# A change to a kernel

A Trainium2 kernel in Tile. Each change is traced through the code before it is run; then its result is given, and at the end why.

## The inputs

From the reference program:

~~~python
D_MODEL = 1024
BATCH = 1
SEQ = 512
DEPTH = 2
N_HEADS = 16
HEAD_DIM = D_MODEL // N_HEADS
D_FF = -(-8 * D_MODEL // (3 * 256)) * 256
N_A_LAYERS = DEPTH // 2
N_B_LAYERS = DEPTH - N_A_LAYERS
BLOCK = 128
ROPE_THETA = 10000.0
NORM_EPS = 1e-6
DILATED_BRANCHES = ((128, 1), (512, 4), (2048, 16))
DEPTH_2 = 1
HG_HEADS = 4
HG_KDIM = 128
HG_VDIM = 128
HG_KWIDTH = HG_HEADS * HG_KDIM
HG_WIDTH = HG_HEADS * HG_VDIM
DA_HEADS = 4
DA_HEAD_DIM = 64
DA_WIDTH = DA_HEADS * 2 * DA_HEAD_DIM
MIX_WIDTH = HG_WIDTH + DA_WIDTH
IN_SIZES = (HG_KWIDTH, HG_KWIDTH, HG_WIDTH, HG_WIDTH, DA_WIDTH, DA_WIDTH, DA_WIDTH)
IN_WIDTH = sum(IN_SIZES)
D_FF_2 = -(-8 * D_MODEL // (3 * 256)) * 256
CHUNK = 64
Q_BLOCK = 128
EPS = 1e-6
N_MOD = 6
_drawn_inputs = setup_inputs
def setup_inputs(seed=0):
    out = dict(first_inputs(seed))
    for name, value in second_inputs(seed + 1).items():
        if name != "x":
            out[name + "_2"] = value
    return out
def setup_inputs(seed=0):
    import zlib
    import numpy as np
    out = dict(_drawn_inputs(seed))
    spreads = {}
    factors = {'norm_mix': 3.272,
     'norm_kv': 8.0,
     'norm_ffn': 2.922,
     'norm_final': 2.708,
     'b_ada_2': 4.443,
     'norm1_w_2': 7.539,
     'hgrn_gnorm_w_2': 8.0,
     'diff_lambda_k1_2': 4.634,
     'diff_lambda_q2_2': 64.0,
     'diff_lambda_k2_2': 64.0,
     'diff_subln_w_2': 64.0,
     'norm2_w_2': 8.0,
     'final_norm_w_2': 7.678}
    for name, (base, spread) in spreads.items():
        noise = np.random.default_rng([zlib.crc32(name.encode()), seed]).standard_normal(out[name].shape)
        drawn = base * np.exp(spread * noise) if base else spread * noise
        out[name] = __import__('jax').numpy.asarray(drawn.astype(out[name].dtype))
    for name, factor in factors.items():
        out[name] = (out[name] * factor).astype(out[name].dtype)
    return out
~~~

## The kernel

This version passes the check below. Parts that the changes do not touch are left out, as marked.

~~~python
import math
from contextlib import ExitStack
import numpy as np
import concourse.bass as bass
import concourse.tile as tile
from concourse import mybir
from concourse._compat import with_exitstack
FT = mybir.dt.float32
FR = mybir.dt.float32r
U8 = mybir.dt.uint8
I32 = mybir.dt.int32
AF = mybir.ActivationFunctionType
OP = mybir.AluOpType
P = 128
T = 512
D = 1024
KT = 8
NTB = 4
FF = 2816
NF = FF // P
HALF = NF // 2
EPS = 1e-6
NEG = -1.0e30
UNIT = 16
LATE = 2
ORDER_IN = (("f", 0), ("va", 0), ("a", 0), ("f", 1), ("vh", 0), ("a", 1), ("va", 1), ("a", 2), ("f", 2), ("a", 3), ("f", 3),
            ("vh", 1), ("g", 0), ("g", 1), ("g", 2), ("g", 3))
ORDER2 = (4, 5, 0, 1, 6, 2, 7, 3)
LAT = 0.2
RAWBUFS = 2
QKBUFS = 2
VZBUFS = 2
AHEAD = 0.4
VEC = {}
_o = 0
for _n, _w in (("norm_mix0", 8), ("norm_mix1", 8), ("norm_kv", 8), ("norm_ffn0", 8), ("norm_ffn1", 8),
               ("norm_final", 8), ("norm1", 8), ("norm2", 8), ("final", 8), ("c", 8), ("b_ada", 48),
               ("gnorm", 1), ("subln", 1), ("lb", 8), ("lam", 256)):
    VEC[_n] = (_o, _w)
    _o += _w
NVEC = _o
CST = {"tri": 0, "nones": 1, "mask0": 2, "ident": 3}
def weight_plan():
    tiles = []
    gains = {}
    def gain(name, width, i0):
        for hu in range(i0 // 8, len(tiles) // 8):
            gains[hu] = (name, width)
    def form_a(name, m_list, nk=KT, k0=0, c0=0):
        for m in m_list:
            for k in range(nk):
                tiles.append((name, (k0 + k) * P, c0 + m * P))
    def form_b(name, c0):
        for k in range(KT):
            for j in range(4):
                tiles.append((name, k * P, c0 + j * P))
    def pair_k(name, ca, cb):
        for k in range(KT):
            for c in (ca, cb):
                tiles.append((name, k * P, c))
    def out_proj(name, order):
        for ks in (order[:KT - LATE], order[KT - LATE:]):
            for m in range(KT):
                for k in ks:
                    tiles.append((name, k * P, m * P))
    def ffn(g, u, d):
        for half in range(2):
            for f in range(half * HALF, (half + 1) * HALF):
                form_a(g, [f])
                form_a(u, [f])
            form_a(d, range(8), nk=HALF, k0=half * HALF)
    for p in range(8):
        if p:
            form_a("w_qkv_a", [p])
            form_a("w_qkv_a", [p], c0=D)
        else:
# ... lines 77 to 79 left out
    ffn("w_gate0", "w_up0", "w_down0")
    while len(tiles) % UNIT:
        tiles.append(None)
    for p in range(8):
        i = len(tiles)
# ... lines 85 to 92 left out
    for what, h in ORDER_IN:
        if what == "f":
            form_a("w_in_2", [h], c0=512)
            form_a("w_in_2", [h], c0=0)
        elif what == "a":
            form_a("w_in_2", [h], c0=2048)
            form_a("w_in_2", [h], c0=2560)
        elif what == "g":
            form_a("w_in_2", [h], c0=1536)
        else:
# ... lines 103 to 107 left out
PLAN, GAINS = weight_plan()
NTILES = len(PLAN)
NUNITS = -(-NTILES // UNIT)
LNEXP = "natural_log_exp_and_others"
SILU = "silu_and_others"
SIGMOID = "sigmoid_and_others"
TABLES = {AF.Exp: LNEXP, AF.Ln: LNEXP, AF.Silu: SILU, AF.Sigmoid: SIGMOID}
class Pool:
    def __init__(self, core, pool):
        self.core, self.pool, self.rings = core, pool, {}
    def tile(self, shape, dtype, name, bufs=1, tag=None):
        t = self.pool.tile(shape, dtype, name=name, tag=tag or name, bufs=bufs)
        ring = self.rings.setdefault(tag or name, [])
        ring.append(t.tensor.name)
        if len(ring) > bufs:
            self.core.inherit(t.tensor.name, ring[-1 - bufs])
        return t
class Core:
    def __init__(self, nc):
        self.nc = nc
        self.pe_t = 0.0
        self.act_t = 0.0
        self.dve_t = 0.0
        self.dma_t = 0.0
        self.flags = {}
        self.free = list(range(8))
        self.held = []
        self.threads = []
        self.spans = {}
        self.table = None
    def _span(self, ap):
        w = ap.ap[0][0]
        lo = ap.offset % w
        hi = lo + 1 + sum(s * (n - 1) for s, n in tuple(ap.ap)[1:])
        name = ap.tensor.name
        if ap.space == bass.MemoryType.PSUM:
            lo, hi = lo // 512 * 512, -(-hi // 512) * 512
        return name, lo, hi
    def inherit(self, name, old):
        t = [max(w, r) for _, _, w, r, _, _ in self.spans.pop(old, [])]
        if t:
            self.spans[name] = [(0, 1 << 30, 0.0, max(t), None, None)]
    def _ready(self, eng, outs, ins):
        t = 0.0
        for aps, write in ((outs, True), (ins, False)):
            for ap in aps:
                name, lo, hi = self._span(ap)
                psum = ap.space == bass.MemoryType.PSUM
                for a, b, w, r, we, re in self.spans.get(name, ()):
                    if a < hi and lo < b:
                        if we != eng:
                            t = max(t, w)
                        if (write or psum) and re != eng:
                            t = max(t, r)
        return t
    def _done(self, eng, outs, ins, t):
        for aps, write in ((ins, False), (outs, True)):
            for ap in aps:
                name, lo, hi = self._span(ap)
                kept = [e for e in self.spans.get(name, ()) if not (lo <= e[0] and e[1] <= hi and (write or e[4] is None
                                                                     and e[3] < t))]
                if not write:
                    kept = [e for e in kept if not (e[0] == lo and e[1] == hi and e[4] is None and e[5] == eng)]
                kept.append((lo, hi, t, 0.0, eng, None) if write else (lo, hi, 0.0, t, None, eng))
                self.spans[name] = kept
    def _run(self, eng, cost, outs, ins):
        t = max(getattr(self, eng), self._ready(eng, outs, ins)) + cost
        setattr(self, eng, t)
        self._done(eng, outs, ins, t + LAT)
        return t + LAT
    def mm(self, out, lhsT, rhs, start, stop, n=512, group=True):
        self.nc.tensor.matmul(out, lhsT, rhs, start=start, stop=stop, skip_group_check=not group)
        n = max(n, 16)
        cost = max(n / 600.0, 0.213) if rhs.dtype == FT else max(n / 2400.0, 0.105)
        return self._run("pe_t", cost + 0.003, [out], [lhsT, rhs])
    def tr(self, out, in_, ident):
        self.nc.tensor.transpose(out, in_, ident)
        return self._run("pe_t", 0.108, [out], [in_])
    def act(self, out, in_, func, n=512, **kw):
        need = TABLES.get(func)
        if need and need != self.table:
            self.preload(need)
        self.nc.scalar.activation(out, in_, func, **kw)
        aps = [kw[k] for k in ("scale", "bias") if k in kw and not isinstance(kw[k], float)]
        outs = [out] + ([kw["accum_out"]] if "accum_out" in kw else [])
        src = 0.05 if in_.space == bass.MemoryType.PSUM else 0.095
        return self._run("act_t", n / 1200.0 + src + (0.09 if aps else 0.0) + 0.09 * (len(outs) - 1), outs, [in_] + aps)
    def preload(self, name):
        if self.table == name:
            return
        self.table = name
        if name != SIGMOID:
            self.nc.scalar.preload_act_table_set(name)
        self.act_t = max(self.act_t, self.pe_t) + 1.28
    def _dve(self, n, rate, outs, ins):
        return self._run("dve_t", n / rate + 0.065 if n > 16 else 0.2, outs, ins)
    def tt(self, out, a, b, op, n=512):
        self.nc.vector.tensor_tensor(out, a, b, op)
        return self._dve(n, 960.0, [out], [a, b])
    def ts(self, out, a, s1, s2, op0, op1=None, n=512, fast=True):
        if op1 is None:
            self.nc.vector.tensor_scalar(out, a, s1, None, op0)
        else:
            self.nc.vector.tensor_scalar(out, a, s1, s2, op0, op1)
        aps = [x for x in (s1, s2) if x is not None and not isinstance(x, (int, float))]
        return self._dve(n + (125 if aps and n > 16 else 0), 1920.0 if fast else 960.0, [out], [a] + aps)
    def stt(self, out, a, s, b, op0, op1, n=512):
        self.nc.vector.scalar_tensor_tensor(out, a, s, b, op0, op1)
        return self._dve(n + (0 if isinstance(s, float) else 58), 960.0, [out],
                         [a, b] + ([] if isinstance(s, float) else [s]))
    def ttr(self, out, a, b, s, first, op0, op1, acc, n=512):
        self.nc.vector.tensor_tensor_reduce(out, a, b, s, first, op0, op1, acc)
        return self._dve(n, 960.0, [out, acc], [a, b])
    def where(self, out, mask, a, n=512):
        self.nc.vector.copy_predicated(out, mask, a)
        return self._dve(n, 960.0, [out], [a, mask, out])
    def recip(self, out, a):
        self.nc.vector.reciprocal(out, a)
        return self._dve(16, 960.0, [out], [a])
    def copy(self, out, a, n=512):
        self.nc.vector.tensor_copy(out, a)
        return self._dve(n, 960.0, [out], [a])
    def dma(self, out, a, kb, sbuf=False):
        self.nc.sync.dma_start(out, a)
        t = max(self.dma_t, self._ready("dma_t", [out], [a] if sbuf else []) + 1.4, self.pe_t + 1.4) + kb / 360.0
        self.dma_t = t
        self._done("dma_t", [out], [a] if sbuf else [], t + 1.6)
        return t + 1.6
    def now(self):
        return self.pe_t + LAT
    def there(self, *aps):
        t = self._ready("pe_t", (), aps)
        if t > self.pe_t:
            yield t
    def set(self, flag, t=0.0):
        self.flags[flag] = t
    def get(self, *flags):
        for f in flags:
            if f not in self.flags:
                yield f
        t = max(self.flags[f] for f in flags)
        if t > self.pe_t:
            yield t
    def alloc(self, n=1):
        if len(self.free) < n:
            yield lambda: len(self.free) >= n
        got, self.free = self.free[:n], self.free[n:]
        t = max((max(e[2], e[3]) for b in got for e in self.spans.get(self.psum, ()) if e[0] <= b * 512 < e[1]),
                default=0.0)
        if t > self.pe_t:
            yield t
        return got
    def reserve(self, banks):
        self.held = [b for b in banks if b not in self.free]
        self.free = [b for b in self.free if b not in banks]
    def release(self, banks):
        self.free += [b for b in banks if b not in self.held]
        self.held = [b for b in self.held if b not in banks]
    def spawn(self, gen, prio=10):
        th = [prio, len(self.threads), gen, None, 0.0]
        self.threads.append(th)
    def run(self, main):
        self.spawn(main, 1000)
        live = self.threads
        while live:
            ready = []
            for th in live:
                c = th[3]
                if c is None or (c in self.flags if isinstance(c, str) else c()):
                    ready.append(th)
            assert ready, ([(th[0], th[3]) for th in live], self.free)
            now = [th for th in ready if th[4] <= self.pe_t]
            if now:
                th = min(now, key=lambda q: (q[0], q[1]))
            else:
                th = min(ready, key=lambda q: q[4])
                self.pe_t = th[4]
            th[3], th[4] = None, 0.0
            try:
                r = next(th[2])
            except StopIteration:
                live.remove(th)
                continue
            if isinstance(r, (int, float)):
                th[4] = r
            else:
                th[3] = r
@with_exitstack
def kernel_body(ctx: ExitStack, tc, wst, wada, xT, vec, cst, rope, bias1, alibi, hmask, out):
    nc = tc.nc
    E = Core(nc)
    ctx.enter_context(tc.manual_schedule())
    persist = ctx.enter_context(tc.tile_pool(name="persist", bufs=1))
    wpool = Pool(E, ctx.enter_context(tc.tile_pool(name="wpool", bufs=1)))
    tmp = Pool(E, ctx.enter_context(tc.tile_pool(name="tmp", bufs=1)))
    psum = ctx.enter_context(tc.tile_pool(name="psum", bufs=1, space=bass.MemoryType.PSUM))
    ps = psum.tile([P, 8, 512], FT, name="ps")
    E.psum = ps.tensor.name
    h = persist.tile([P, KT, T], FT, name="h")
    xh = persist.tile([P, KT, T], FR, name="xh")
    xl = persist.tile([P, KT, T], FR, name="xl")
    vt = persist.tile([P, NVEC], FT, name="vt")
    ident = persist.tile([P, P], FT, name="ident")
    cr = persist.tile([P, 4, P], FR, name="cr")
    ones = persist.tile([P, 1], FT, name="ones")
    mod = persist.tile([P, 48], FT, name="mod")
    sc = persist.tile([P, KT], FT, name="sc")
    acc = persist.tile([P, T], FT, name="acc")
    acc2 = persist.tile([P, T], FT, name="acc2")
    rb = persist.tile([P, T], FT, name="rb")
    rc = persist.tile([P, 4, NTB], FT, name="rc")
    gv = persist.tile([P, 64], FT, name="gv")
    def V(name, k=0, n=1):
        o, _ = VEC[name]
        return vt[:, o + k:o + k + n]
    def C(name):
        return cr[:, CST[name], :]
    raw, half_hi, half_lo, pending = {}, {}, {}, {}
    state = {"loaded": 0, "prepped": 0, "i": 0}
    NHALF = -(-NTILES // 8)
    def load_unit(split=1):
        u = state["loaded"]
        t = wpool.tile([P, UNIT * P], FT, name="wraw", bufs=RAWBUFS)
        n = min(UNIT, NTILES - u * UNIT) * P
        s = n // split
        for i in range(split):
            E.dma(t[:, i * s:(i + 1) * s], wst[u, :, i * s:(i + 1) * s], s / 2)
        raw[u] = t
        state["loaded"] += 1
    def finish(hu):
        while pending[hu]:
            if pending[hu][0][0] > E.pe_t:
                yield pending[hu][0][0]
            else:
                lower(hu)
    def lower(hu):
        _, op, args, w = pending[hu].pop(0)
        op(*args, n=w)
    def prep_half(split=1):
        hu = state["prepped"]
        t0 = hu * 8
        u, b = divmod(hu, 2)
        n = min(8, NTILES - t0) * P
        src = raw[u][:, b * 1024:b * 1024 + n]
        hi = wpool.tile([P, 1024], FR, name="whi", bufs=3)
        lo = wpool.tile([P, 1024], FR, name="wlo", bufs=3)
        g = GAINS.get(hu)
        name, w = g or (None, n // split)
        todo = pending[hu] = []
        for i in range(n // w):
            c = slice(i * w, (i + 1) * w)
            if g:
                v = V(name, PLAN[t0 + i * (w // P)][1] // P)
                d = E.act(hi[:, c], src[:, c], AF.Copy, scale=v, n=w)
                todo.append((d, E.stt, (lo[:, c], src[:, c], v, hi[:, c].bitcast(FT), OP.mult, OP.subtract), w))
            else:
                d = E.act(hi[:, c], src[:, c], AF.Copy, n=w)
                todo.append((d, E.tt, (lo[:, c], src[:, c], hi[:, c].bitcast(FT), OP.subtract), w))
        E.spawn(finish(hu), 8)
        half_hi[hu], half_lo[hu] = hi, lo
        state["prepped"] += 1
    def wtile(i, n=1, look=2, top=NHALF - 1):
        hu = i // 8
        while state["prepped"] <= min(hu + look, top):
            while state["loaded"] <= min(state["prepped"] // 2 + RAWBUFS - 1, NUNITS - 1):
                load_unit()
            prep_half()
        while pending[hu]:
            lower(hu)
        o = (i % 8) * P
        return half_hi[hu][:, o:o + n * P], half_lo[hu][:, o:o + n * P]
    def take(n):
        i = state["i"]
        state["i"] += n
        return i
    def skip_to_unit():
        state["i"] = -(-state["i"] // UNIT) * UNIT
    HALVES = (slice(0, T // 2), slice(T // 2, T))
    FULL = slice(0, T)
    def xs(k):
        return xh[:, k, :], xl[:, k, :]
    def mm3(o, w, x, first, last, n=T):
        E.mm(o, w[0], x[0], first, False, n=n)
        E.mm(o, w[0], x[1], False, False, n=n)
        E.mm(o, w[1], x[0], False, last, n=n)
    def frees(flag):
        return lambda k: E.set(f"{flag}{k}", E.now())
    def gemm_a(bank, i0, x=xs, nk=KT, stride=1, look=2, top=NHALF - 1, cols=FULL, hook=None, need=None, ks=None):
        n = cols.stop - cols.start
        ks = ks or range(nk)
        for k in ks:
            if need:
                yield from E.get(f"{need}{k}")
            a, b = x(k)
            w = wtile(i0 + k * stride, look=look, top=top)
            yield from E.there(*w, a[:, cols], b[:, cols])
            mm3(ps[:, bank, cols], w, (a[:, cols], b[:, cols]), k == ks[0], k == ks[-1], n)
            if hook:
                hook(k)
            yield
    def gemm_two(banks, i0, hook=None, need=None, sk=1, sm=KT, halves=None):
        for t, cols in enumerate(halves or (FULL,)):
            for k in range(KT):
                if hook:
                    hook(k)
                if need:
                    yield from E.get(f"{need}{k}_{t}" if halves else f"{need}{k}")
                for y in range(2):
                    w = wtile(i0 + sk * k + sm * y, look=2 - y if sm > 1 else 2)
                    yield from E.there(*w, xh[:, k, cols], xl[:, k, cols])
                    mm3(ps[:, banks[y], cols], w, (xh[:, k, cols], xl[:, k, cols]), k == 0, k == KT - 1,
# ... lines 419 to 434 left out
    def split_hi(k, gain=None):
        if gain is None:
            return E.act(xh[:, k, :], h[:, k, :], AF.Copy)
        return E.act(xh[:, k, :], h[:, k, :], AF.Copy, scale=V(gain, k))
    def split_lo(k, gain=None):
        if gain is None:
            return E.tt(xl[:, k, :], h[:, k, :], xh[:, k, :].bitcast(FT), OP.subtract)
        return E.stt(xl[:, k, :], h[:, k, :], V(gain, k), xh[:, k, :].bitcast(FT), OP.mult, OP.subtract)
    def square(a, k, gain=None, c=FULL):
        n = c.stop - c.start
        if k == 0:
            q = a[:, c]
        elif n == T:
            q = tmp.tile([P, T], FT, name="sq", bufs=2)
        else:
            q = tmp.tile([P, n], FT, name="sqh", bufs=4)
        if gain is None:
            return q, E.act(q, h[:, k, c], AF.Square, n=n)
        return q, E.act(q, h[:, k, c], AF.Square, scale=V(gain, k), n=n)
    SPLIT = {"L2": KT - 2, "Z": KT - 2, "F2": 0}
    def update(m, bank, tag, x=True, gain=None, scale=None, gain2=None, after=None, t=None):
        c = FULL if t is None else HALVES[t]
        n = c.stop - c.start
        if scale is None:
            d = E.tt(h[:, m, c], ps[:, bank, c], h[:, m, c], OP.add, n=n)
        else:
            d = E.stt(h[:, m, c], ps[:, bank, c], scale(m), h[:, m, c], OP.mult, OP.add, n=n)
        E.release([bank])
        if tag is None:
            return
        yield d
        if x and after is None:
            d1 = split_hi(m, gain)
            yield d1
            d1 = split_lo(m, gain)
            E.set(f"{tag}x{m}", d1)
        if m:
            yield from E.get(f"{tag}a{m - 1}" + (f"_{t}" if t is not None and m > SPLIT[tag] else ""))
        q, d = square(acc, m, c=c)
        if gain2:
            q2, d2 = square(acc2, m, gain2, c)
        yield d
        if m:
            d = E.tt(acc[:, c], acc[:, c], q, OP.add, n=n)
        if gain2:
            yield d2
            if m:
                d = E.tt(acc2[:, c], acc2[:, c], q2, OP.add, n=n)
        E.set(f"{tag}a{m}" + ("" if t is None else f"_{t}"), d)
        if x and after is not None:
            yield from E.get(f"{after}{m}")
            d1 = split_hi(m, gain)
# ... lines 487 to 489 left out
    ALL = tuple(range(NTB))
    BLOCKS = ((0, 1), (2, 3))
    def col_sums(src, bank, tbs=ALL, c0=0):
        for tb in tbs:
            E.mm(ps[:, bank, c0 + tb:c0 + tb + 1], src[:, tb * P:(tb + 1) * P], ones, True, True, n=16)
    def rsqrt_cols(dst, m, n=NTB):
        t = tmp.tile([P, 3, n], FT, name="rs", bufs=4)
        yield E.act(t[:, 0], m, AF.Ln, n=4)
        yield E.act(t[:, 1], t[:, 0], AF.Exp, scale=-0.5, n=4)
        E.tt(t[:, 2], t[:, 1], t[:, 1], OP.mult, n=4)
        E.tt(t[:, 2], t[:, 2], m, OP.mult, n=4)
        E.ts(t[:, 2], t[:, 2], -0.5, 1.5, OP.mult, OP.add, n=4)
        yield E.tt(dst, t[:, 1], t[:, 2], OP.mult, n=4)
    def rstd_cols(dst, src, bank, width, tbs=ALL):
        col_sums(src, bank, tbs)
        yield E.now()
        n = len(tbs)
        m = tmp.tile([P, n], FT, name="ms", bufs=4)
        yield E.ts(m, ps[:, bank, tbs[0]:tbs[0] + n], 1.0 / width, EPS, OP.mult, OP.add, n=4)
        yield from rsqrt_cols(dst, m, n)
    def bcast(src, bank, tbs=ALL):
        for i, tb in enumerate(tbs):
            E.tr(ps[:, bank, tb * P:(tb + 1) * P], src[:, i:i + 1].to_broadcast([P, P]), ident)
    def norm(tag, cols, banks=None, table=None, gate=None):
        yield from E.get(f"{tag}a{KT - 1}")
        if gate:
            yield from E.get(gate)
        b = banks or (yield from E.alloc())
        preload()
        yield from rstd_cols(rc[:, 0], acc, b[0], D)
        if table:
            preload(table)
        E.set(cols, E.pe_t)
        bcast(rc[:, 0], b[0])
        yield E.now()
        E.set(f"{tag}rb", E.act(rb, ps[:, b[0], :], AF.Copy))
        if banks is None:
            E.release(b)
    def preload(name=LNEXP):
        E.preload(name)
    KEYS = (((1, 0), (3, 384)), ((2, 0),), ((0, 0),))
    QRYS = (((2, 0), (0, 384)), ((1, 0),), ((3, 0),))
    GW = (512, 256, 512)
    KPOS = {j: (g, c0) for g, bl in enumerate(KEYS) for j, c0 in bl}
    ZB = ((0, 1), (2,), (3, 4))
    def zv(g, hd, c0, c1):
        if g == 1:
            return ps[:, 2, hd * 256 + c0:hd * 256 + c1]
        return ps[:, ZB[g][hd], c0:c1]
    def zview(g):
        if g == 1:
            return ps[:, 2, :].rearrange("p (hd n) -> p hd n", hd=2)
        return ps[:, ZB[g][0]:ZB[g][0] + 2, :]
    def make_pad(pool):
        t = pool.tile([P, 2, 2, P], FR, name="pad")
        nc.gpsimd.memset(t.bitcast(FT), 0.0)
        return t
    def fill_pad(pad, hi, lo, c0):
        for i, a in enumerate((hi, lo)):
            for hd in range(2):
                r = slice(hd * 64, hd * 64 + 64)
                if i:
                    d = E.copy(pad[r, i, hd, :], a[r, c0:c0 + P], n=P)
                else:
                    E.act(pad[r, i, hd, :], a[r, c0:c0 + P], AF.Copy, n=P)
        return d
    PASSES = ((0, 0), (0, 1), (1, 0))
    def out_operand(tag, o, flags, xfree, order=tuple(range(KT))):
        def add_k(k):
            yield from E.get(*flags[k], f"{xfree}{k}")
            yield E.act(xh[:, k, :], o[:, k, :], AF.Copy)
            E.set(f"{tag}k{k}", E.tt(xl[:, k, :], o[:, k, :], xh[:, k, :].bitcast(FT), OP.subtract))
        for k in order:
            E.spawn(add_k(k), 5)
    def out_proj(tag, upd, order=tuple(range(KT)), scale=None, halves=None):
        def partial(m, b):
            yield E.now()
            if scale is None:
                E.tt(h[:, m, :], ps[:, b, :], h[:, m, :], OP.add)
            else:
                E.stt(h[:, m, :], ps[:, b, :], scale(m), h[:, m, :], OP.mult, OP.add)
            E.release([b])
        early, late = order[:KT - LATE], order[KT - LATE:]
# ... lines 573 to 584 left out
        i += KT * len(early)
        for t, cols in enumerate(halves or (FULL,)):
            n = cols.stop - cols.start
            for m0 in range(0, KT, 4):
# ... lines 589 to 602 left out
    def ffn(tag, pool, explicit, upd, split=False):
        ph = [pool.tile([P, T], FR, name=f"ph{i}") for i in range(HALF)]
        pl = [pool.tile([P, T], FR, name=f"pl{i}") for i in range(HALF)]
        def act_chain(half, f, bg, bu):
            if half:
                yield from E.get(f"{tag}d{f}")
            s = pool.tile([P, T], FT, name="fs", bufs=2)
# ... lines 610 to 612 left out
            else:
                yield from E.get(f"{tag}rb")
                g = pool.tile([P, T], FT, name="fg", bufs=2)
                u = pool.tile([P, T], FT, name="fu", bufs=2)
# ... lines 617 to 622 left out
            yield d
            yield E.act(ph[f], s, AF.Copy)
            E.set(f"{tag}p{half}_{f}", E.tt(pl[f], s, ph[f].bitcast(FT), OP.subtract))
        for half in range(2):
            for f in range(HALF):
# ... lines 628 to 645 left out
                for m in range(last, KT):
                    b = yield from E.alloc()
                    yield from gemm_a(b[0], i + (m - last) * HALF, lambda k: (ph[k], pl[k]), nk=HALF, cols=HALVES[t],
                                      top=NHALF - 1 if t else (i + (KT - last) * HALF - 1) // 8)
                    E.spawn(upd(m, b[0], half, t), 3)
    E.dma(h[:, 0, :], xT[:, 0, :], 256)
    load_unit(split=4)
    E.dma(vt, vec, 200)
    E.dma(h[:, 1, :], xT[:, 1, :], 256)
    craw = tmp.tile([P, 4, P], FT, name="craw", tag="sq", bufs=2)
    E.dma(craw, cst, 256)
    E.dma(h[:, 2, :], xT[:, 2, :], 256)
    load_unit()
    for k in range(3, KT):
        E.dma(h[:, k, :], xT[:, k, :], 256)
    nc.vector.memset(ones, 1.0)
    preload()
    def evac_v(tag, pool, p, bank, vz, keep=False):
        yield from E.get(f"{tag}0rb")
        f = pool.tile([P, T], FT, name="vT", bufs=2)
        d = E.tt(f, ps[:, bank, :], rb, OP.mult)
        E.release([] if keep else [bank])
        if keep:
            E.set("Az1_-1", d)
        yield d
        if p >= VZBUFS:
            yield from E.get(f"{tag}pv{p - VZBUFS}")
        b = yield from E.alloc()
        for j in range(NTB):
            E.tr(ps[:, b[0], j * P:(j + 1) * P], f[:, j * P:(j + 1) * P], ident)
        yield E.now()
        t = vz[p] = pool.tile([P, NTB, 4, 64], FR, name="vz", bufs=VZBUFS)
        z = ps[:, b[0], :].rearrange("p (j hd e) -> p j hd e", j=NTB, hd=2)
        hi = t[:, :, 0:4:3, :]
        yield E.act(hi, z, AF.Copy)
        d = E.tt(t[:, :, 1:3, :], z, hi.bitcast(FT), OP.subtract)
        E.release(b)
        E.set(f"{tag}v{p}", d)
    def pv(tag, pool, p, w, vz, o):
        def evac(hd, bank):
            yield E.now()
            r, x = slice(hd * 64, hd * 64 + 64), slice(64 - hd * 64, 128 - hd * 64)
            t = pool.tile([P, T], FT, name="pvt")
            yield E.act(t[r, :], ps[x, bank, :], AF.Copy)
            d = E.tt(o[r, p, :], ps[r, bank, :], t[r, :], OP.add)
            E.release([bank])
            E.set(f"{tag}o{p}_{hd}", d)
        yield from E.get(f"{tag}w0_{p}", f"{tag}v{p}")
        for hd in range(2):
            b = yield from E.alloc()
            for x, j in enumerate((1, 3, 2, 0)):
                g, c0 = KPOS[j]
                yield from E.get(f"{tag}w{g}_{p}", f"{tag}v{p}")
                n = T - P * j
                for y in range(2):
                    E.mm(ps[:, b[0], j * P:], vz[p][:, j, 2 * hd:2 * hd + 2, :].rearrange("p x e -> p (x e)"),
                         w[g][y][:, hd, c0:c0 + n], not x and not y, True, n=n, group=False)
            if hd:
                E.set(f"{tag}pv{p}", E.now())
            E.spawn(evac(hd, b[0]), 4)
    def attention0(pool):
        o = pool.tile([P, KT, T], FT, name="o")
        vz, pad = {}, make_pad(pool)
        qk = {}
        def evac_qk(p, which, bank, scale, keep=False):
            yield from E.get("A0rb")
            f = pool.tile([P, T], FT, name="qkf", bufs=2)
            d = E.stt(f, ps[:, bank, :], scale, rb, OP.mult, OP.mult)
            E.release([] if keep else [bank])
            if keep:
                E.set("Az2_-1", d)
            yield d
            if p >= QKBUFS:
                yield from E.get(f"Aqk{p - QKBUFS}")
            hi = pool.tile([P, T], FR, name=which + "hi", bufs=QKBUFS)
            lo = pool.tile([P, T], FR, name=which + "lo", bufs=QKBUFS)
            qk[which, p] = (hi, lo)
            yield E.act(hi, f, AF.Copy)
            d = E.tt(lo, f, hi.bitcast(FT), OP.subtract)
            if which == "k":
                yield d
                if p:
                    yield from E.get(f"Aqk{p - 1}")
                d = fill_pad(pad, hi, lo, 2 * P)
            E.set(f"A{which}{p}", d)
        def first_hook(k):
            if k == 0:
                for kk in range(2):
                    split_hi(kk, "norm_mix0")
                    E.set(f"A0x{kk}", split_lo(kk, "norm_mix0"))
                E.act(cr, craw, AF.Copy)
                E.copy(ident, craw[:, 3, :], n=P)
            if k + 2 < KT:
# ... lines 739 to 741 left out
            if k:
                d = E.tt(acc, acc, q, OP.add)
            E.set(f"A0a{k}", d)
        def pair(p):
# ... lines 746 to 748 left out
            def chain(g):
# ... lines 750 to 752 left out
                t = e[g] = pool.tile([P, 2, GW[g]], FT, name=f"e{g}")
                yield E.ts(t.bitcast(I32), z[g].bitcast(I32), 0x7FFFFFFF, None, OP.bitwise_and, n=n, fast=False)
                yield E.act(t, t, AF.Exp, scale=-1.0, n=n)
                yield E.act(t, t, AF.Ln, bias=1.0, n=n)
                yield E.stt(t, z[g], 0.0, t, OP.max, OP.add, n=n)
                if p:
                    yield from E.get(f"Asp{g}_{p - 1}")
                hi = pool.tile([P, 2, GW[g]], FR, name=f"sph{g}")
                lo = pool.tile([P, 2, GW[g]], FR, name=f"spl{g}")
                sp[g] = (hi, lo)
                yield E.act(hi, t, AF.Copy, n=n)
                E.set(f"As{g}_{p}", E.tt(lo, t, hi.bitcast(FT), OP.subtract, n=n))
            def weights(g):
                n = 2 * GW[g]
# ... lines 767 to 774 left out
                hi = pool.tile([P, 2, GW[g]], FR, name=("wh0", "wh1", "sph2")[g])
                lo = pool.tile([P, 2, GW[g]], FR, name=("wl0", "wl1", "spl2")[g])
                w[g] = (hi, lo)
                yield E.act(hi, e[g], AF.Copy, n=n)
                d = E.tt(lo, e[g], hi.bitcast(FT), OP.subtract, n=n)
                E.set(f"Ae{g}_{p}")
                E.set(f"Aw{g}_{p}", d)
            def suffix(j):
                g, c0 = KPOS[j]
                for hd in range(2):
                    for j2 in range(3, j - 1, -1):
                        g2, c2 = KPOS[j2]
                        n = T - P * j2
                        for i in range(2):
                            E.mm(zv(g, hd, c0 + P * (j2 - j), c0 + T - P * j),
                                 C("tri") if j2 == j else C("nones"), sp[g2][i][:, hd, c2:c2 + n],
                                 False, True, n=n, group=False)
            yield from E.get(f"Aq{p}", f"Ak{p}")
            q, kk = qk["q", p], qk["k", p]
            for g, blocks in enumerate(KEYS):
                yield from E.get(f"Az{g}_{p - 1}")
                for a, b in PASSES:
                    for j, c0 in blocks:
                        for hd in range(2):
# ... lines 799 to 801 left out
                            if g == 1:
                                st, mv, first = pad[:, a, hd, :], q[b][:, j * P:], first and not hd
                            E.mm(zv(g, hd, c0, c0 + T - P * j), st, mv, first, False, n=T - P * j, group=False)
                for j, c0 in blocks:
# ... lines 806 to 822 left out
            E.set(f"Asp2_{p}", E.now())
        state["i"] = 0
        prep_half(split=2)
        E.reserve(range(5))
# ... lines 827 to 829 left out
        for p in range(8):
            if p == 0:
# ... lines 832 to 835 left out
                E.spawn(pair(p), 10 + p)
            for which, scale in (("q", 0.125), ("k", 1.0))[:2 * (p > 0)]:
                if p >= QKBUFS:
                    yield from E.get(f"Aqk{p - QKBUFS}")
                early = (p, which) == (1, "q")
                b = (3,) if early else (yield from E.alloc())
                yield from gemm_a(b[0], take(KT))
                E.spawn(evac_qk(p, which, b[0], scale, early), 4)
                if which == "k":
                    E.spawn(pair(p), 10 + p)
# ... lines 846 to 848 left out
            yield from gemm_a(b[0], take(KT), hook=frees("Ax") if p == 7 else None)
            E.spawn(evac_v("A", pool, p, b[0], vz, not p), 4)
        yield from out_proj("O0", lambda m, b, t: update(m, b, "F0", gain="norm_ffn0", after="O0r"))
    def ada(pool):
        tiles = []
        def load():
            i = len(tiles)
            if i < 6 * KT:
                wt = pool.tile([P, D], FT, name="adaw", bufs=4)
                E.dma(wt, wada[i // KT, i % KT], 512)
                tiles.append(wt)
        yield from E.get("F0rb")
        for _ in range(3):
            load()
        yield E.pe_t + 15.0
        yield E.act(sc, V("c", 0, KT), AF.Silu, n=8)
        for j in range(6):
            a = pool.tile([P, D], FT, name="adacc", bufs=2)
            for k in range(KT):
# ... lines 868 to 870 left out
                else:
                    d = E.stt(a, tiles[i], sc[:, k:k + 1], a, OP.mult, OP.add, n=D)
                load()
                yield max(E.pe_t + 4.0, d)
            b = yield from E.alloc(2)
            for y in range(2):
                E.mm(ps[0:1, b[y], :], ones, a[:, y * 512:(y + 1) * 512], True, True)
            yield E.now()
            row = pool.tile([1, D], FT, name="adar", bufs=2)
            for y in range(2):
                d = E.act(row[:, y * 512:(y + 1) * 512], ps[0:1, b[y], :], AF.Copy)
                E.release([b[y]])
            r8 = pool.tile([KT, P], FT, name="ada8", bufs=2)
# ... lines 884 to 886 left out
            yield E.now()
            E.tt(mod[:, j * 8:j * 8 + 8], ps[:, b[0], 0:8], V("b_ada", j * 8, 8), OP.add, n=8)
            E.release(b)
        E.set("mod", E.now())
    X0 = (0, 4, 6)
    def softmax_rows(s, g, z, bias, mx, den):
        d = 0.0
        c = X0[g]
        for i, c0 in QRYS[g]:
            n = P * (i + 1)
            for hd in range(2):
                d = E.ttr(s[:, hd, c0:c0 + n], z(hd, c0, c0 + n), bias[:, T - n:], 1.0, 2 * NEG, OP.add,
                          OP.max, mx[:, c:c + 1], n=n)
                c += 1
# ... lines 901 to 913 left out
    def attention1(pool):
        o = pool.tile([P, KT, T], FT, name="o")
        vz, pad = {}, make_pad(pool)
        bias = pool.tile([P, T], FT, name="bias")
        rp = pool.tile([P, 2, T], FT, name="rp")
# ... lines 919 to 921 left out
        def evac_qk(p, which, bank, scale, x):
# ... lines 923 to 925 left out
            f = pool.tile([P, T], FT, name="rf", bufs=2)
            fs = pool.tile([P, T], FT, name="rfs", bufs=2)
            t1 = pool.tile([P, T], FT, name="rt", bufs=2)
# ... lines 929 to 939 left out
            hi = pool.tile([P, T], FR, name=which + "hi", bufs=2)
            lo = pool.tile([P, T], FR, name=which + "lo", bufs=2)
# ... lines 942 to 951 left out
        def rope_scale():
            yield from E.get("B0rb")
            for i in range(2):
                d = E.tt(rp[:, i, :], rp[:, i, :], rb, OP.mult)
            E.set("Brope", d)
        def pair(p):
            last = p == 7
            mx = pool.tile([P, 8], FT, name="mx", bufs=2)
            den = pool.tile([P, 8], FT, name="den", bufs=2)
            s, w = [None] * 3, [None] * 3
            def rows(g):
                s[g] = pool.tile([P, 2, GW[g]], FT, name=f"s{g}")
# ... lines 964 to 975 left out
            def weights(g):
# ... lines 977 to 981 left out
                hi = pool.tile([P, 2, GW[g]], FR, name=f"wh{g}")
                lo = pool.tile([P, 2, GW[g]], FR, name=f"wl{g}")
# ... lines 984 to 1050 left out
    def explicit_x(bank, gain, shift, tag, t):
        c = HALVES[t]
        n = T // 2
        for k in range(KT):
            u = tmp.tile([P, n], FT, name="ut", bufs=3)
            yield E.tt(u, ps[:, bank, c], h[:, k, c], OP.mult, n=n)
            E.act(u, u, AF.Identity, scale=gain(k), bias=shift(k), n=n)
            yield E.act(xh[:, k, c], u, AF.Copy, n=n)
            E.set(f"{tag}x{k}_{t}", E.tt(xl[:, k, c], u, xh[:, k, c].bitcast(FT), OP.subtract, n=n))
    def mod_col(j):
        return lambda k: mod[:, j * 8 + k:j * 8 + k + 1]
    ga, gb = gv[:, 0:8], gv[:, 8:16]
    def modulation():
        yield from E.get("mod")
        for g, j, names in ((ga, 8, ("norm1", "norm_final")), (gb, 32, ("norm2",))):
            E.ts(g, mod[:, j:j + 8], 1.0, None, OP.add, n=8)
            for n in names:
                d = E.tt(g, g, V(n, 0, 8), OP.mult, n=8)
        E.set("mods", d)
    def norm_in(t):
# ... lines 1071 to 1079 left out
        m = tmp.tile([P, 2, 2], FT, name="mi", bufs=4)
        e = tmp.tile([P, 2], FT, name="me", bufs=4)
# ... lines 1082 to 1084 left out
        rr = tmp.tile([P, 2, 2], FT, name="ri", bufs=4)
# ... lines 1086 to 1092 left out
    def residual_in():
        yield from E.get("L2n0", "L2n1")
        b = yield from E.alloc()
        bcast(rc[:, 0], b[0])
        yield E.now()
        yield E.act(rb, ps[:, b[0], :], AF.Copy)
        E.release(b)
        for k in range(KT):
            E.stt(h[:, k, :], h[:, k, :], V("norm_final", k), rb, OP.mult, OP.mult)
            yield E.dve_t + 1.0
        E.set("L2h", E.dve_t)
    def norm_half(tag, t, bank):
        tbs = BLOCKS[t]
        yield from E.get(f"{tag}a{KT - 1}_{t}")
        b = yield from E.alloc(2)
        bank += b
        if t == 0:
            preload()
        r = tmp.tile([P, 2], FT, name="rh", bufs=4)
        yield from rstd_cols(r, acc, b[0], D, tbs)
        bcast(r, b[1], tbs)
        yield E.now()
    def norm_mid(tag, t, gain, shift):
        b = []
        yield from norm_half(tag, t, b)
        yield from explicit_x(b[1], gain, shift, tag, t)
        if t:
            preload(SILU)
        E.release(b)
    def head_norm(pool, bank, width, gain, dst):
        yield E.now()
        q = pool.tile([P, T], FT, name="hsq", bufs=2)
        d = E.act(q, ps[:, bank, :], AF.Square)
        yield d
        E.act(dst, ps[:, bank, :], AF.Copy)
        c = tmp.tile([P, NTB], FT, name="hc", bufs=4)
        yield from rstd_cols(c, q, bank, width)
        bcast(c, bank)
        yield E.now()
        yield E.stt(dst, dst, gain, ps[:, bank, :], OP.mult, OP.mult)
    def layer2(pool):
        o = pool.tile([P, KT, T], FT, name="o")
        vh = pool.tile([P, NTB, 512], FT, name="vh")
        va = pool.tile([P, NTB, 512], FT, name="va")
        hm = pool.tile([P, 7, P], U8, name="hm")
        hmf = pool.tile([P, 7, P], FT, name="hmf", tag="at", bufs=2)
# ... lines 1139 to 1141 left out
        def setup():
# ... lines 1143 to 1149 left out
            lp = pool.tile([P, 2, 64], FT, name="lp")
# ... lines 1151 to 1162 left out
        def evac_f(hd, bank):
            yield from E.get("Csetup")
            if hd >= 2:
                yield from E.get(f"Chgo{hd - 2}")
            f = pool.tile([P, T], FT, name="hf", bufs=2)
            k = pool.tile([P, T], FT, name="hk", bufs=2)
            fq[hd] = [f, k]
            yield E.act(f, ps[:, bank, :], AF.Sigmoid)
            E.release([bank])
            yield E.ts(f, f, om[:, hd:hd + 1], lb[:, hd:hd + 1], OP.mult, OP.add)
            E.set(f"Cf{hd}", E.ts(k, f, -1.0, 1.0, OP.mult, OP.add))
        def evac_q(hd, bank):
            if hd >= 2:
                yield from E.get(f"Chgo{hd - 2}")
            q = pool.tile([P, T], FT, name="hq", bufs=2)
            fq["q", hd] = q
            E.set(f"Chq{hd}", E.act(q, ps[:, bank, :], AF.Copy))
            E.release([bank])
        def evac_a(hd, which, bank):
            if hd >= 1:
                yield from E.get(f"Cqk{hd - 1}")
            hi = pool.tile([P, T], FR, name=which + "hi")
            lo = pool.tile([P, T], FR, name=which + "lo")
            qk[which, hd] = (hi, lo)
            scale = 0.125 if which == "q" else 1.0
            yield E.act(hi, ps[:, bank, :], AF.Copy, scale=scale)
            d = E.stt(lo, ps[:, bank, :], scale, hi.bitcast(FT), OP.mult, OP.subtract)
            E.release([bank])
            E.set(f"C{which}{hd}", d)
        def evac_g(hd, bank):
            yield from E.get(f"Chgo{hd}")
            sg = pool.tile([P, T], FT, name="sg", tag="hf", bufs=2)
            yield E.act(sg, ps[:, bank, :], AF.Silu)
            E.release([bank])
            E.set(f"Co{hd}", E.tt(o[:, hd, :], o[:, hd, :], sg, OP.mult))
        def vcols(dst, half, flag):
# ... lines 1199 to 1210 left out
            def evac():
                yield E.now()
                for y in range(2):
                    d = E.act(dst[:, 2 * y:2 * y + 2, half * 256:half * 256 + 256],
                              ps[:, b[y], :].rearrange("p (a b) -> p a b", a=2), AF.Copy)
                    E.release([b[y]])
                    yield d
                E.set(f"{flag}{half}", d)
            E.spawn(evac(), 4)
        def one(evac, *args, **kw):
            b = yield from E.alloc()
            yield from gemm_a(b[0], take(KT), **kw)
            E.spawn(evac(*args, b[0]), 4)
        def hgrn(heads):
            for hd in heads:
# ... lines 1226 to 1228 left out
                at = pool.tile([P, 10, P], FT, name="at", bufs=2)
                a4 = at[:, 0:4, :]
                def blocks(b):
                    for t4 in range(4):
                        c = slice(t4 * P, (t4 + 1) * P)
                        E.mm(ps[:, b, c], k[:, c], q[:, c], True, True, n=P)
# ... lines 1235 to 1287 left out
        AB = (0, 2, 0)
        TB = (0, 2, 1)
        biases = []
        def load_bias(hd):
            biases.append(pool.tile([P, T], FT, name="al", bufs=2))
            E.dma(biases[-1], alibi[hd], 256)
        def attn():
            yield lambda: not E.held
            load_bias(0)
            for hd in range(4):
# ... lines 1298 to 1301 left out
                avh = pool.tile([P, NTB, P], FR, name="avh")
                avl = pool.tile([P, NTB, P], FR, name="avl")
# ... lines 1304 to 1308 left out
                mx = pool.tile([P, 8], FT, name="mx")
                den = pool.tile([P, 8], FT, name="den")
                s, w = [None] * 3, [None] * 3
                def rows(g):
                    s[g] = pool.tile([P, 2, GW[g]], FT, name=f"s{g}")
# ... lines 1314 to 1326 left out
                def weights(g):
                    n = GW[g]
                    yield E.now()
                    z = ps[:, TB[g], 0:n]
                    hi = pool.tile([P, n], FR, name=f"wh{g}")
                    lo = pool.tile([P, n], FR, name=f"wl{g}")
                    w[g] = (hi, lo)
                    yield E.act(hi, z, AF.Copy, n=n)
                    E.set(f"Cw{g}_{hd}", E.tt(lo, z, hi.bitcast(FT), OP.subtract, n=n))
# ... lines 1336 to 1393 left out
    def final(t):
        c = HALVES[t]
        b = []
        yield from norm_half("Z", t, b)
        for k in range(KT):
            E.stt(h[:, k, c], h[:, k, c], V("final", k), ps[:, b[1], c], OP.mult, OP.mult, n=T // 2)
            E.dma(out[:, k, c], h[:, k, c], 128, sbuf=True)
            yield E.dve_t
    def down(nxt, **kw):
        def upd(m, b, half, t=None):
            return update(m, b, nxt if half else None, scale=kw.get("scale"), x=kw.get("x", True),
                          gain2=kw.get("gain2"), t=t)
        return upd
    def main():
        with tc.tile_pool(name="attn0", bufs=1) as pool:
            pool = Pool(E, pool)
            yield from attention0(pool)
        with tc.tile_pool(name="ffn0", bufs=1) as pool:
# ... lines 1412 to 1418 left out
        with tc.tile_pool(name="attn1", bufs=1) as pool:
            pool = Pool(E, pool)
            yield from attention1(pool)
        with tc.tile_pool(name="ffn1", bufs=1) as pool:
# ... lines 1423 to 1428 left out
        with tc.tile_pool(name="layer2", bufs=1) as pool:
# ... lines 1430 to 1433 left out
        with tc.tile_pool(name="ffn2", bufs=1) as pool:
# ... lines 1435 to 1439 left out
def _cols(a):
    return np.ascontiguousarray(a.reshape(-1, P).T)
# ... lines 1442 to 1455 left out
    mult = (dist <= 128).astype(int) + (dist % 4 == 0) + (dist % 16 == 0)
# ... lines 1457 to 1491 left out
_ORDER = ("wst", "wada", "xT", "vec", "cst", "rope", "bias1", "alibi", "hmask")
def kernel(**inputs):
# ... lines 1494 to 1497 left out
    args = [nc.dram_tensor(n, arrays[n].shape, mybir.dt.from_np(arrays[n].dtype), kind="ExternalInput").ap()
            for n in _ORDER]
    out = nc.dram_tensor("out", (P, KT, T), FT, kind="ExternalOutput").ap()
# ... lines 1501 to 1506 left out
~~~

## The check

Each version is built for the chip and then run in the instruction-level simulator with its race detector on. The run must end, and the outputs must be finite and agree with the reference within bounds. A version can fail by a data race, a semaphore race, a deadlock, NaN or inf, wrong values, a read of memory that it has not written, or a refusal by the build. The simulator fills memory that was never written with NaN and refuses most reads of bytes that still belong to an earlier tile. Tile gives a tile its slot at its first write; tiles of one tag take their slots in the order in which the code first writes them, while other ready work may be reordered; a deadlock over slots is found when the kernel is built. The race detector takes semaphore waits and drains, with what follows from them, as order. Queue order serves between TensorE's matmuls and transposes, except in the row-tile case below; on another engine it does not order a compute instruction's write after an earlier compute instruction's read, whatever the distance. It also counts as data races, when nothing orders them, two engines on one PSUM bank and 32-partition quadrant, reads included; two matmuls from different row tiles of one tiling mode into one bank and quadrant; and two Pool instructions in which different Q7 cores both read or both write the same 16 partitions, the cores being counted from each operand's start partition. A wait on an engine's compute instruction covers its earlier compute instructions. Most reads of SBUF or PSUM bytes last written under another tensor's name are refused, padding included.

## Change 1, to the kernel above

~~~diff
--- before.py
+++ after.py
@@ -31,6 +31,8 @@
 QKBUFS = 2
 VZBUFS = 2
 AHEAD = 0.4
+SLACK = 0.3
+FORCE = 3
 VEC = {}
 _o = 0
 for _n, _w in (("norm_mix0", 8), ("norm_mix1", 8), ("norm_kv", 8), ("norm_ffn0", 8), ("norm_ffn1", 8),
@@ -322,7 +324,7 @@
         return vt[:, o + k:o + k + n]
     def C(name):
         return cr[:, CST[name], :]
-    raw, half_hi, half_lo, pending = {}, {}, {}, {}
+    raw, half_hi, half_lo, highs, lows = {}, {}, {}, {}, {}
     state = {"loaded": 0, "prepped": 0, "i": 0}
     NHALF = -(-NTILES // 8)
     def load_unit(split=1):
@@ -334,15 +336,36 @@
             E.dma(t[:, i * s:(i + 1) * s], wst[u, :, i * s:(i + 1) * s], s / 2)
         raw[u] = t
         state["loaded"] += 1
+    def raise_(hu):
+        out, a, w, v, op, args = highs[hu].pop(0)
+        d = E.act(out, a, AF.Copy, n=w) if v is None else E.act(out, a, AF.Copy, scale=v, n=w)
+        lows[hu].append((d, op, args, w))
+    def lower(hu):
+        _, op, args, w = lows[hu].pop(0)
+        op(*args, n=w)
     def finish(hu):
-        while pending[hu]:
-            if pending[hu][0][0] > E.pe_t:
-                yield pending[hu][0][0]
+        hs, ls = highs[hu], lows[hu]
+        while hs or ls:
+            th = max(E.act_t - SLACK, E._ready("act_t", [hs[0][0]], [hs[0][1]])) if hs else 1e9
+            tl = max(E.dve_t - SLACK, ls[0][0]) if ls else 1e9
+            if min(th, tl) > E.pe_t:
+                yield min(th, tl)
+            elif th <= E.pe_t:
+                raise_(hu)
             else:
                 lower(hu)
-    def lower(hu):
-        _, op, args, w = pending[hu].pop(0)
-        op(*args, n=w)
+        load_ahead()
+    def flush(hu):
+        while highs.get(hu):
+            raise_(hu)
+        while lows.get(hu):
+            lower(hu)
+    def load_ahead():
+        while state["loaded"] < NUNITS:
+            old = 2 * (state["loaded"] - RAWBUFS)
+            if any(x >= state["prepped"] or highs[x] or lows[x] for x in range(max(old, 0), old + 2)):
+                break
+            load_unit()
     def prep_half(split=1):
         hu = state["prepped"]
         t0 = hu * 8
@@ -353,27 +376,33 @@
         lo = wpool.tile([P, 1024], FR, name="wlo", bufs=3)
         g = GAINS.get(hu)
         name, w = g or (None, n // split)
-        todo = pending[hu] = []
+        todo, lows[hu] = [], []
+        highs[hu] = todo
         for i in range(n // w):
             c = slice(i * w, (i + 1) * w)
             if g:
                 v = V(name, PLAN[t0 + i * (w // P)][1] // P)
-                d = E.act(hi[:, c], src[:, c], AF.Copy, scale=v, n=w)
-                todo.append((d, E.stt, (lo[:, c], src[:, c], v, hi[:, c].bitcast(FT), OP.mult, OP.subtract), w))
+                todo.append((hi[:, c], src[:, c], w, v, E.stt,
+                             (lo[:, c], src[:, c], v, hi[:, c].bitcast(FT), OP.mult, OP.subtract)))
             else:
-                d = E.act(hi[:, c], src[:, c], AF.Copy, n=w)
-                todo.append((d, E.tt, (lo[:, c], src[:, c], hi[:, c].bitcast(FT), OP.subtract), w))
-        E.spawn(finish(hu), 8)
+                todo.append((hi[:, c], src[:, c], w, None, E.tt,
+                             (lo[:, c], src[:, c], hi[:, c].bitcast(FT), OP.subtract)))
+        E.spawn(finish(hu), 900)
         half_hi[hu], half_lo[hu] = hi, lo
         state["prepped"] += 1
     def wtile(i, n=1, look=2, top=NHALF - 1):
         hu = i // 8
         while state["prepped"] <= min(hu + look, top):
-            while state["loaded"] <= min(state["prepped"] // 2 + RAWBUFS - 1, NUNITS - 1):
-                load_unit()
+            if state["prepped"] // 2 not in raw:
+                for x in range(state["prepped"]):
+                    flush(x)
+                load_ahead()
             prep_half()
-        while pending[hu]:
-            lower(hu)
+        if highs[hu] or lows[hu]:
+            flush(hu)
+            load_ahead()
+        if i % 8 >= FORCE:
+            flush(hu + 1)
         o = (i % 8) * P
         return half_hi[hu][:, o:o + n * P], half_lo[hu][:, o:o + n * P]
     def take(n):
~~~

### Trace

1. The hunks.
- `SLACK = 0.3`, `FORCE = 3`: two new constants.
- `pending` becomes `highs` and `lows`, Python lists per half `hu`.
- `raise_` issues the ScalarE copy into `whi`; `lower` issues the VectorE op into `wlo`; `finish` paces both and ends with `load_ahead()`; `flush` issues all that is left of one half; `load_ahead` issues DMAs into `wraw` (`RAWBUFS` = 2).
- `prep_half` calls `tile()` for `whi` and `wlo` (`bufs=3`) but defers the write of `hi`; the priority of `finish` goes from 8 to 900.
- `wtile` loses the eager load loop, and gains a flush when the raw unit is missing, a flush of `hu`, and a flush of `hu + 1` when `i % 8 >= 3`.
- No PSUM bank, shape, engine or operand type changes; no explicit semaphore is touched.

2. Operands. `raise_` issues `E.act(out, a, AF.Copy, scale=v, n=w)` with `out = hi[:, c]`, `a = src[:, c]`: SBUF to SBUF on ScalarE, the tuple unpacked in the order it is packed (`hi, src, w, v, op, args`). `lower` runs `E.tt` or `E.stt` on VectorE with SBUF operands starting at partition 0. Pool tags and `bufs` are unchanged, so the space does not grow.

3. Can `lo` be computed before `hi` is written? An entry enters `lows[hu]` only in `raise_`, after the `E.act` of the same columns. `flush` empties `highs` before `lows`. Closed by `lows[hu].append(...)` standing after the copy.

4. Can a matmul read a half not yet written? `wtile` runs `if highs[hu] or lows[hu]: flush(hu)` before it returns. `highs[hu]` exists, since the loop prepares up to `min(hu + look, top)`. `flush(hu + 1)` uses `.get`, so an unprepared or non-existent half at the end is skipped.

5. Is `raw[u]` present when `prep_half` needs it? The start loads units 0 and 1, so `loaded` = 2, and `prep_half(split=2)` prepares half 0. With `prepped` = 2u and u not in `raw`, all halves below 2u are flushed; `load_ahead` has `old = 2(u - 2)` and tests halves 2u-4 and 2u-3, both prepared and empty, so unit u loads. The next trip tests 2u-2 and 2u-1, also empty, so unit u+1 loads too. The third tests 2u, `x >= prepped`, and stops. For u = 2: halves 0 and 1 are tested and unit 2 loads. On the last trip `loaded < NUNITS` ends the loop.

6. Is a `wraw` slot overwritten too early, or waited on in a cycle? Unit u takes the slot of unit u-2, and its DMA is traced only after every reader of u-2 (the highs and lows of its two halves) is traced. Tile orders the write after those reads by semaphore. All waits point back in trace order, so this ring closes.

7. Does a deferred write of `whi` precede the last read of the slot's earlier owner? Half h takes the slot of h-3. The old code wrote `hi` at `prep_half`; the new code writes it at that point or later. A later first write can only fall after more of the readers of h-3. The new `flush(hu + 1)` only touches halves already prepared. For `wlo`, the earliest lowering still follows `prep_half` and its `raise_`. No earlier write arises.

8. Can the halves now be first written out of order? This is new: the write of `hi` is deferred to each half's own `finish` thread, and, except when the raw unit is missing, `wtile` flushes only `hu` and `hu + 1`. Sequential use: `wtile(0)` prepares halves 1 and 2 and flushes 0. At i = 3 half 1 is flushed. At i = 8 half 3 is prepared, at i = 11 half 2 is flushed. Threads for halves 2 and 3 can be live together between i = 8 and i = 11.
- `run` picks `min(now, key=(prio, len(threads) at spawn))` among threads whose wake time has passed. The second key is the list length at spawn, and finished threads are removed, so a later `finish` can carry a smaller key than an earlier one.
- A newly spawned thread has wake time 0.0 and is evaluated afresh, while the older one sleeps until a stale `th`, or waits for its raw DMA or slot through `E._ready`.
- So half h+1 being raised before half h is possible in the model; the timing cannot be run by hand.

9. What follows if half h+1 is first written before half h, both prepared? Slots go by first write. Take h+1 = hu+2, prepared at tile 8·hu. Live tiles are hu (in use) and, once written, hu+1 and hu+2. Half hu-1 has had all its matmuls traced in sequential use, so its slot frees, and hu-2's slot was already free. The first of the two writes takes one free slot and the second takes the other. Three live tiles fit three slots in either order. If slots were bound by the `tile()` order instead, h+1 takes the slot of hu-1 and h that of hu-2, both with their readers traced earlier. Either way no cycle forms.

10. Non-sequential use. `gemm_two` with `sm > 1` uses `look=2 - y`: halves a (y = 0) and a+1 (y = 1) are both read, and both calls prepare up to a+2. Live: a, a+1, a+2, three slots. The FFN tail rereads tiles for `HALVES[t]` with `top` capping preparation at the last half of the reread range; `flush(hu + 1)` prepares nothing, so the cap holds. With the late part of `out_proj`, 16 tiles are reread; the deciding lines of `out_proj`, `gemm_b` and `ffn` are left out.

11. Can a half be skipped, so that its lists stay full or a tile stays unwritten? `skip_to_unit` may pass over padding halves, but these are still prepared in order, and their `finish` thread or the forced `flush(x)` writes them. A skipped half written late could be overtaken by later halves only within the window of step 9, because `flush(hu)` of a later half follows at once; with one skipped half s unwritten, halves s+1 and s+2 may be prepared while s is pending only until the raw unit is missing: unit s//2+2 cannot load until s is empty, which forces the flush. That can make s be written after s+1, when s-1 and older are dead, so a slot is free.

12. Builder loop. `finish` yields a time above `pe_t` or issues an instruction; when all threads sleep, `run` advances `pe_t`. With another thread emptying the lists, `while hs or ls` ends, since `hs` and `ls` are the same list objects. No string or lambda wait is added, so `assert ready` is not newly exposed.

13. Neighbours. On ScalarE the `Copy` moves among Exp, Ln, Silu and Sigmoid work; `AF.Copy` is not in `TABLES`, and the Trainium skill, "ScalarE: Activation LUTs", states that copy is in every table set. It uses no accumulator. Same-engine hazards lie on tracked tiles, for which Tile emits the waits. The removed load loop carried no explicit wait.

14. Weighing. The arithmetic is unchanged and only issue order moves. The riskiest new access is the deferred first write of `whi`/`wlo` and the reuse of `wraw`; the lines `if any(x >= state["prepped"] or highs[x] or lows[x] ...): break` and `if highs[hu] or lows[hu]: flush(hu)` close them. The residual risk is a slot deadlock from out-of-order first writes in unprinted callers. The version should pass.

Verdict before the run: it passes the check (chance of passing: 84 in 100).

### Result

The version deadlocked.

~~~text
DeadlockException: Deadlock detected!
Tile pvt_6023 (needed by I-6024, InstActivation from kernel.py::192) is waiting for a slot of tag 'pvt' (without tag= or offset=, a tile's tag is its name) of pool 'attn1' (bufs=1); all of that tag's slots are held by pvt_6021.
If the tiles on a line above must be live at the same time, raise bufs= for their tag or give some of them another tag.
  line 1530, in kernel: with tile.TileContext(nc) as tc:
~~~

## Trying a fix

The message says that pvt_6023, first written by the activation I-6024, needs the one slot of tag pvt in pool attn1, still held by pvt_6021. The tag belongs to pv: evac writes t with E.act, yields until the time that the model gives that copy, and only then reads t with E.tt. Each head has its own evac thread, so nothing but the timing model keeps a second thread from issuing its copy during that yield. Then the second tile's first write stands before the first tile's last read in the issue order, and the slot never frees if that read stands on VectorE behind work that needs ScalarE work issued at or behind the blocked copy. Change 1 set it off, likely by its deferred and burst copies from raise_ and flush, which move act_t and the wake times. A repair that keeps `bufs=1` can put each copy after the preceding head's add. The existing flags o{p}_{hd} mark that add, and a wait on them costs no space, whereas bufs=2 would.

~~~diff
--- before.py
+++ after.py
@@ -714,4 +714,6 @@
         def evac(hd, bank):
             yield E.now()
+            if hd or p:
+                yield from E.get(f"{tag}o{p}_0" if hd else f"{tag}o{p - 1}_1")
             r, x = slice(hd * 64, hd * 64 + 64), slice(64 - hd * 64, 128 - hd * 64)
             t = pool.tile([P, T], FT, name="pvt")
~~~

The flag is set just after E.tt is issued, and no yield stands between the wait and the next E.act, so two pvt tiles are never open together, within a pair or across pairs. No space is added. Banks may stay held a little longer, but the earlier evac releases its own without waiting on a later one. The main risk is another ring guarded only by the model's timing, in attn1 or later, which this deadlock hid. Chance of passing: 70 in 100.

The patched version passed the check.

The run confirms that the two added lines close the deadlock; the patched version was not run on a chip. The patch cures the fault: no `pvt` copy is issued before the preceding add. It gives up a head's freedom to issue its copy earlier, and its bank may stay held longer. Whether heads of one pair or of two met is not shown. The calls of `pv` are in left-out lines, so only the passing run shows that each awaited add is always reached. `vT` in `evac_v` also holds slots over yields; its spacing rests partly on left-out lines.

## Why change 1 failed

The rule comes from the message: a tile waits for a slot of its tag, and tiles that must be live together need more `bufs` or another tag. These two need not be: the second copy can wait for the first tile's add. Likely `tc.manual_schedule()` keeps the releasing `E.tt` behind the blocked copy. The same lines stand in the passing kernel, protected only by the cost model's timing: there no `E.act` blocked on the slot held up the `E.tt` that frees it.

On a chip. The build stops while the instructions are being ordered, so no program exists and nothing reaches a chip.

The trace in hindsight. No step visited `pv`. Step 14's conclusion "The version should pass" is false. Its "The arithmetic is unchanged and only issue order moves" holds, but it treated the new order as harmless outside the weight rings, and it looked for the remaining slot risk in unprinted callers although `evac` in `pv` is printed. Step 13 closed the neighbours with "Same-engine hazards lie on tracked tiles, for which Tile emits the waits", which covers races but not a slot that cannot be freed. Step 8 saw that `run` picks threads by modelled time, yet applied this only to `finish`.

The printed `evac` had no `E.get` guard of the kind that `evac_v` has for `vz`. That this timing hits the window could not be computed by hand, but the exposure was visible.

The residual risk named in step 14, out-of-order first writes of `whi`/`wlo`, is no fault in the runs shown: the patched version keeps those lines and passes.

To carry over. When a change alters timing or priorities in a cost model that decides the trace order of generator threads, check every tile tag whose thread yields between first write and last read: where, in the issue order, the tiles of that tag inside the window together outnumber `bufs`, the last read that frees a slot must not stand, by data or by the engines' fixed order, behind the write that waits for that slot. Modelled timing may happen to avoid the deadlock, as in the kernel before the change; an explicit wait on a flag keeps the tiles apart whatever the times are.
